# A change to a kernel

A Trainium2 kernel in raw Bass. Each change is traced through the code before it is run; then its result is given, and at the end why.

## The inputs

From the reference program:

~~~python
D_MODEL = 1024
BATCH = 1
SEQ = 512
DEPTH = 2
DEC_BATCH = 8
DEC_SEQ = 8
PAST_LEN = 512
PAGE_SIZE = 128
N_MIXERS = 2
N_FOX_LAYERS = (DEPTH + 1) // 2
N_MLSTM_LAYERS = DEPTH // 2
FOX_HEADS = 16
FOX_HEAD_DIM = D_MODEL // FOX_HEADS
FOX_Q_BLOCK = 128
FOX_IN = 3 * D_MODEL + FOX_HEADS
MLSTM_HEADS = 8
MLSTM_DV = D_MODEL // MLSTM_HEADS
MLSTM_DK = MLSTM_DV // 2
MLSTM_CHUNK = 64
MLSTM_IN = 2 * MLSTM_HEADS * MLSTM_DK + 2 * D_MODEL + 2 * MLSTM_HEADS
MOE_GROUPS = 4
MOE_EXPERTS_PER_GROUP = 8
MOE_EXPERTS = MOE_GROUPS * MOE_EXPERTS_PER_GROUP
MOE_TOP_K = 2
MOE_HIDDEN = 256
RMS_EPS = 1e-6
F32 = jnp.float32
kernel_name = 'hybrid_fox_mlstm_hmoe_step'
~~~

The reference program's inputs, by name, type and shape:

~~~text
x_prompt: float32 [1, 512, 1024]
x_sample: float32 [8, 8, 1024]
cache_k: float32 [1, 40, 128, 16, 64]
cache_v: float32 [1, 40, 128, 16, 64]
cache_logf: float32 [1, 40, 128, 16]
page_table: int32 [8, 4]
state_C: float32 [1, 8, 8, 64, 128]
state_n: float32 [1, 8, 8, 64]
state_m: float32 [1, 8, 8]
norm_mix: float32 [2, 1024]
norm_ffn: float32 [2, 1024]
norm_final: float32 [1024]
fox_w_in: float32 [1, 1024, 3088]
fox_b_f: float32 [1, 16]
fox_w_out: float32 [1, 1024, 1024]
mlstm_w_in: float32 [1, 1024, 3088]
mlstm_b_i: float32 [1, 8]
mlstm_b_f: float32 [1, 8]
mlstm_head_norm: float32 [1, 8, 128]
mlstm_w_out: float32 [1, 1024, 1024]
moe_w_group: float32 [2, 1024, 4]
moe_b_group: float32 [2, 4]
moe_w_router: float32 [2, 1024, 32]
moe_b_router: float32 [2, 32]
moe_w_gate: float32 [2, 32, 1024, 256]
moe_w_up: float32 [2, 32, 1024, 256]
moe_w_down: float32 [2, 32, 256, 1024]
~~~

## The kernel

This version passes the check below. Parts that the changes do not touch are left out, as marked.

~~~python
from contextlib import ExitStack
import numpy as np
import concourse.bass as bass
from concourse import mybir
F32 = mybir.dt.float32
I32 = mybir.dt.int32
U32 = mybir.dt.uint32
ALU = mybir.AluOpType
ACT = mybir.ActivationFunctionType
AX = mybir.AxisListType.X
P = 128
D = 1024
KC = D // P
PROMPT, SB, SS = 512, 8, 8
SAMP = SB * SS
NT = PROMPT // P + 1
TOK = PROMPT + SAMP
ROWS = [P] * (NT - 1) + [SAMP]
FH, FD = 16, 64
PAIRS = FH // 2
PAGE, NPAGE = 128, 4
PAST = PAGE * NPAGE
MH, MK, MV = 8, 64, 128
MPAIRS = MH // 2
GROUPS, PER, EXP, HID = 4, 8, 32, 256
# ... lines 26 to 39 left out
OFFSET, CW = {}, 0
# ... lines 41 to 43 left out
LATER = [sum(PROMPT - k * P for k in range(t)) for t in range(NT)]
# ... lines 45 to 48 left out
FOX_AT, FOX_W = {}, 0
# ... lines 50 to 79 left out
    def __init__(self, eng, sem, base=0):
        self.eng, self.sem, self.base, self.n = eng, sem, base, 0
# ... lines 82 to 89 left out
def trunk(nc, i, o):
    with ExitStack() as ctx:
        def lasting(name):
            return ctx.enter_context(nc.semaphore(name))
# ... lines 94 to 96 left out
        def sem(name):
            while len(taken) <= len(phases):
                taken.append([])
            taken[len(phases)].append(name)
            return sets[len(phases) % 2][len(taken[len(phases)]) - 1]
        def sb(name, shape, dt=F32, where=ctx):
            return where.enter_context(nc.sbuf_tensor(name, shape, dt))
        ps = ctx.enter_context(nc.psum_tensor("ps", [P, 8, 512], F32))
# ... lines 105 to 114 left out
        turned = sb("turned", [P, KC, TOK])
# ... lines 116 to 119 left out
        half = sb("half", [P, 1])
        share = [sb(f"share{j}", [P, NT]) for j in range(2)]
        def const(name, p=P):
            at, w = OFFSET[name]
            return cst[0:p, at:at + w]
        ident = const("ident")
        passed = lasting("passed")
# ... lines 127 to 136 stand in the diff
        def log_sigmoid_act(act, neg_abs, e, u, lnu, bent, rounded, logged):
            act.wait_ge(bent, 1)
# ... lines 139 to 153 left out
        def fox():
            dx = ExitStack()
            pages = sb("pages", [1, SB * NPAGE], I32, where=dx)
            arena = sb("fox_arena", [P, FOX_W], where=dx)
            def part(name, w=None):
                at, full = FOX_AT[name]
                return arena[:, at:at + (w or full)]
            qT = part("qT").rearrange("p (c t) -> p c t", c=PAIRS)
            kT = part("kT").rearrange("p (c t) -> p c t", c=PAIRS)
            v = part("v").rearrange("p (n d) -> p n d", n=NT)
            tri = part("tri").rearrange("p (u h k) -> p u h k", u=2, h=2)
            fox_project(pages, arena, qT, kT, v, tri)
# ... lines 166 to 172 stand in the diff
                         negc_dram[2 * p:2 * p + 2, 0:n].unsqueeze(0).broadcast_to([P, 2, n])).then_inc(landed, 16)
        def mask_rows(pool, tri, p, t, masked):
            own = tri[:, (p + 1) % 2, :, TRI[t] + t * P:TRI[t] + (t + 1) * P]
            pool.tensor_tensor(own, own, const("neg_causal").unsqueeze(1).broadcast_to([P, 2, P]), ALU.add).then_inc(masked, 1)
        def fox_project(pages, arena, qT, kT, v, tri):
            L = NT - 1
            HT = TOK // 2
# ... lines 180 to 182 left out
            knat = rows
            late = FOX_AT["kpg"][0]
            wblk = arena[:, late:late + 3 * KC * 512].rearrange("p (r c n) -> p r c n", r=3, c=KC)
# ... lines 186 to 203 left out
            w_in = [sem(f"fw_in{s}") for s in range(3)]
# ... lines 205 to 208 left out
            past_in, past_turned, past_kept = lasting("past_in"), sem("past_turned"), sem("past_kept")
# ... lines 210 to 213 left out
            w_view = i["fox_w_in"][0].rearrange("(p c) n -> p c n", c=KC)
            BLOCKS = (2, 3, 4, 5, 0, 1)
            def load_gain(eng, layer, k, landed):
                g = i["norm_ffn" if k else "norm_mix"]
                eng.dma_start(gains[:, 2 * layer + k, :], g[layer, :].rearrange("(p c) -> p c", c=KC)).then_inc(landed, 16)
# ... lines 219 to 316 left out
            def pe_(pe):
# ... lines 318 to 347 left out
                for m in range(2 * L):
                    blk, n = divmod(m, L)
# ... lines 350 to 379 left out
            def keep_values(eng, m):
                who = m % 2
                if m < 2 * L:
                    blk, n = divmod(m, L)
                    eng.wait_ge(v_done, m + 1)
                    dst, src = v[:, n, blk * 512:blk * 512 + 512], ps[:, m % 4, :]
                else:
                    blk = m - 2 * L
# ... lines 388 to 393 left out
            def act_(act):
# ... lines 395 to 409 left out
                for g in range(PAIRS):
                    act.wait_ge(q_done, g + 1)
                    bank = 2 * ((g + 2) % 4)
# ... lines 413 to 475 left out
        def fox_attention(part, qT, kT, v, pages, w0):
# ... lines 477 to 506 left out
            masked, s_done, m_done = sem("pa_masked"), sem("pa_s_done"), sem("pa_m_done")
# ... lines 508 to 511 left out
            k_in, v_in = [sem(f"dk_in{u}") for u in range(RING)], [lasting(f"dv_in{u}") for u in range(RING)]
# ... lines 513 to 520 left out
            def sp_(sp):
# ... lines 522 to 544 left out
                sp.wait_ge(s_done, STEPS)
                sp.wait_ge(dec_own, PREP)
                keys_in(2)
                for b in range(2, SB):
                    if b + 1 < SB:
                        sp.wait_ge(kt_done, PAIRS * (b - 1))
# ... lines 551 to 557 stand in the diff
                sp.wait_ge(do_done, SB - 1)
                for c in range(2, 6):
                    w_chunk(c)
                sp.wait_ge(dtopped, SB)
                w_chunk(6)
                w_chunk(7)
                sp.wait_ge(kt_done, PAIRS * SB)
                for n in range(NT - 1):
                    sp.dma_start(x[:, n, :], i["x_prompt"][0, n * P:(n + 1) * P, :]).then_inc(x_again, 16)
            def pool_(pool):
# ... lines 568 to 579 left out
                for h in range(2):
                    r = slice(h * FD, (h + 1) * FD)
                    for j in range(2):
                        at = 16 * j + 8 * h
# ... lines 584 to 591 left out
                for b in range(SB):
# ... lines 593 to 598 left out
                    if b == 1:
                        pool.wait_ge(s_done, STEPS)
# ... lines 601 to 670 left out
            def d_scores(pe, b):
# ... lines 672 to 679 left out
                for bank, keys in ((4, KT_), (5, kS)):
                    for j in range(2):
                        for g in range(4):
                            p = 2 * g + j
                            mm = pe.matmul(ps[32 * g:32 * g + 32, bank, 0:keys.shape[2]], qbd[:, b, p, :], keys[:, p, :],
                                           start=(j == 0), stop=(j == 1))
                mm.then_inc(ds_done, 1)
            def d_turn_out(pe, b):
                pe.wait_ge(do_kept, b + 1)
                for t in range(2):
                    mm = pe.transpose(ps[:, 6, t * P:(1 + t) * P], d_o[:, t * P:(t + 1) * P], ident)
                mm.then_inc(dot_done, 1)
            def pe_(pe):
# ... lines 693 to 704 left out
                for b in range(SB + 1):
                    if 0 < b < SB:
                        pe.wait_ge(k_in[b % RING], 64 * (b // RING + 1))
                        d_turn_keys(pe, b, range(0, 4))
                    if b:
                        d_turn_weights(pe, b - 1)
                    if b < SB:
                        d_turn_keys(pe, b, range(4, PAIRS))
                    if b:
                        d_values(pe, b - 1)
                    if b < SB:
                        d_scores(pe, b)
                    if b:
                        d_turn_out(pe, b - 1)
            def keep_turned(eng, s, h):
                p, t = divmod(s, QT_)
                eng.wait_ge(t_done, 2 * s + h + 1)
                if p and t == 0:
                    eng.wait_ge(pv_done, p)
# ... lines 724 to 779 left out
            def dve_(dve):
# ... lines 781 to 863 left out
                    if b < SB:
                        d_maximum(b)
# ... lines 866 to 881 stand in the diff
            sg, hid = spare[:, 4 * D:4 * D + HID], spare[:, 4 * D + HID:4 * D + 2 * HID]
            wr = sb(tag + "wr", [P, KC, SLOT], where=mx)
            lb = sb(tag + "lb", [P, 1], where=mx)
            lT = sb(tag + "lT", [P, NT * P], where=mx)
            oh = lT[:, 0:2 * NT * EXP].rearrange("p (j n e) -> p j n e", j=2, n=NT)
            et = lT[0:1, 0:MORE * EXP].rearrange("p (m e) -> p m e", e=EXP)
            s5 = {n: sb(tag + n, [P, NT], where=mx) for n in ("gmax", "pg", "v1", "v2", "ex", "den", "gtop")}
            s10 = {n: sb(tag + n, [P, 2, NT], where=mx) for n in ("top", "r", "dd", "fl", "g", "md", "tl")}
# ... lines 890 to 900 left out
            tilesel = sb(tag + "tilesel", [P, 2 * NT, 2, EXP], where=mx)
            more_sel = tilesel[:, :, :, 0:MORE]
            more_hit = wr[:].rearrange("p c s -> p (c s)")[:, 0:2 * NT * MORE].rearrange("p (k t) -> p k t", t=MORE)
            row = sb(tag + "row", [P, 2, STATIC], U32, where=mx)
            more_row = sb(tag + "more_row", [P, 2, MORE // 2], U32, where=mx)
            held = [gu[n // 4][:].rearrange("p h k c n -> p (h k c n)")[:, n % 4 * 2 * D:(n % 4 + 1) * 2 * D] for n in range(NT)]
            back.append(held)
# ... lines 908 to 914 stand in the diff
            cleared_, wr_in, lg_done, lT_kept, lg_turned = (sem(tag + "cleared"), sem(tag + "wr_in"), sem(tag + "lg_done"),
# ... lines 916 to 919 left out
            scattered = lasting(tag + "scattered")
            gu_in, down_in = [sem(tag + f"gu_in{s}") for s in range(SLOTS)], [sem(tag + f"down_in{s}") for s in range(SLOTS)]
            x_in = [lasting(tag + f"x_in{u}") for u in range(2)]
# ... lines 923 to 929 left out
            more_w, more_x = sem(tag + "more_w"), lasting(tag + "more_x")
# ... lines 931 to 934 left out
            def load_gate_up(sp, p):
                for half in range(2):
                    for k, name in enumerate(("moe_w_gate", "moe_w_up")):
                        sp.dma_start(gu[p % SLOTS][:, half, k],
                                     i[name][layer, 2 * p + half].rearrange("(p c) n -> p c n", c=KC)).then_inc(gu_in[p % SLOTS], 16)
            def load_gate_up_part(sp, p, u):
                cs = slice(u * KC // 2, (u + 1) * KC // 2)
                for half in range(2):
                    for k, name in enumerate(("moe_w_gate", "moe_w_up")):
                        sp.dma_start(gu[p % SLOTS][:, half, k, cs, :],
                                     i[name][layer, 2 * p + half].rearrange("(p c) n -> p c n", c=KC)[:, cs, :]).then_inc(fine_in[p][u], 16)
            def wait_gate_up(pe, p, c):
# ... lines 947 to 949 left out
                elif c == 0:
                    pe.wait_ge(gu_in[p % SLOTS], 64 * sum(q not in FINE for q in range(p % SLOTS, p + 1, SLOTS)))
            def load_down(sp, p):
                for half in range(2):
                    sp.dma_start(wd[p % SLOTS][:, half],
                                 i["moe_w_down"][layer, 2 * p + half].rearrange("(p c) n -> p c n", c=2)).then_inc(down_in[p % SLOTS], 16)
            def keep_row_tile(sp, n):
# ... lines 957 to 965 stand in the diff
                sp.dma_start(lb[GROUPS:LG, :], i["moe_b_router"][layer:layer + 1, :].rearrange("a n -> n a"), allow_slow_non_contiguous=True).then_inc(wr_in, 16)
# ... lines 967 to 978 left out
                for p in range(SLOTS, STATIC + 1):
                    if p in FINE:
                        for u in range(2):
                            sp.wait_ge(gu_half if p == SLOTS and u == 0 else gu_done, p - SLOTS + 1)
                            load_gate_up_part(sp, p, u)
                    elif p < STATIC:
                        sp.wait_ge(gu_done, p - SLOTS + 1)
                        load_gate_up(sp, p)
                    if p > SLOTS:
                        sp.wait_ge(y_done, p - SLOTS)
                        load_down(sp, p - 1)
                if layer == 1:
                    sp.wait_ge(gu_done, STATIC - 1)
                    sp.dma_start(last_gain[1], i["norm_final"].rearrange("(a d) -> a d", a=1).broadcast_to([P, D])).then_inc(gl_in, 16)
# ... lines 993 to 1004 left out
            def late_(sp):
                sp.wait_ge(scattered, 1)
                for n in range(NT):
                    sp.dma_start(held[n][0:ROWS[n], :], y_dram[2 * n * P:2 * (n * P + ROWS[n]), :].rearrange("(p j) d -> p (j d)", j=2)
                                 ).then_inc(back_in[layer][n], 16)
            def rows_of(k, p):
                return row[:, k, p:p + 1] if p < STATIC else more_row[:, k, p - STATIC:p - STATIC + 1]
            def gather(pool, p, s, landed):
                pool.indirect_dma_start(xg[:, s, :], None, h_dram[layer], bass.IndirectOffsetOnAxis(ap=rows_of(0, p), axis=0),
                                        bounds_check=TOK - 1, oob_is_err=False).then_inc(landed, 16)
            def scatter(pool, p, s, landed):
                pool.wait_ge(y_kept_a, p + 1)
                pool.wait_ge(y_kept_v, p + 1)
                pool.indirect_dma_start(y_dram, bass.IndirectOffsetOnAxis(ap=rows_of(1, p), axis=0), y[:, s, :], None,
                                        bounds_check=2 * TOK - 1, oob_is_err=False).then_inc(landed, 16)
            def pool_(pool):
                pool.memset(wr[:], 0.0).then_inc(cleared_, 1)
                pool.memset(lb[:], 0.0).then_inc(cleared_, 1)
# ... lines 1023 to 1039 left out
                with pool.If(live > 0):
                    for q in range(MORE // 2):
                        with pool.If(live > 2 * q):
                            pool.wait_ge(xt_done, STATIC + q)
                            gather(pool, STATIC + q, 0, more_x)
                            scatter(pool, STATIC + q, 0, more_out)
# ... lines 1046 to 1056 stand in the diff
                        if c == KC - 1:
                            mm.then_inc(multiplied, 1)
                pe.wait_ge(added, 1)
                for c in range(KC):
                    for half in range(2):
                        mm = pe.matmul(ps[half * SAMP:(half + 1) * SAMP, half, :], turned[:, c, PROMPT:TOK],
# ... lines 1063 to 1369 left out
            def dve_(dve):
                dve.memset(lT[:, TOK:], 0.0).then_inc(lT_kept, 1)
                dve.memset(both[:, NT, :], 0.0).then_inc(both_ready, 1)
                if layer == 0:
                    dve.wait_ge(x_again, 16 * (NT - 1))
# ... lines 1375 to 1408 left out
            mx.close()
        def combine(dve, layer, n, j, combined):
# ... lines 1411 to 1413 left out
            else:
# ... lines 1415 to 1425 stand in the diff
            m0T = sb("m0T", [MH, SB], where=small)
            gate_rows = rows[0:MH].rearrange("p n d -> p (n d)")
            z, neg_abs, e, u, lnu, ii = (gate_rows[:, n * TOK:(n + 1) * TOK] for n in range(6))
            lf, bb, a, g, negg, m = lnu, z, neg_abs, e, u, lnu
            EXW = 2 * TOK + SAMP + SB
            ex = gate_rows[:, 6 * TOK:6 * TOK + EXW]
            enm, wk = ex[:, 0:TOK], ex[:, TOK:2 * TOK]
            wint, carry = ex[:, 2 * TOK:2 * TOK + SAMP], ex[:, 2 * TOK + SAMP:EXW]
# ... lines 1434 to 1442 left out
            w_in = [sem(f"mw_in{s}") for s in range(3)]
# ... lines 1444 to 1451 left out
            w_view = i["mlstm_w_in"][0].rearrange("(p c) n -> p c n", c=KC)
            GATES = 2 * MH * MK + 2 * D
# ... lines 1454 to 1460 stand in the diff
                sp.dma_start(wg[:, :, 32:32 + MH], w_view[:, :, GATES + MH:GATES + 2 * MH]).then_inc(wg_in, 16)
# ... lines 1462 to 1465 left out
                sp.dma_start(hnorm[:], i["mlstm_head_norm"].rearrange("a h v -> a (h v)").broadcast_to([P, D])
# ... lines 1467 to 1473 left out
                sp.dma_start(negg_dram, negg).then_inc(g_out, 16)
# ... lines 1475 to 1481 left out
                for b in range(SB):
                    sp.dma_start(C[:, b, :, 0:MV], i["state_C"][0, b].rearrange("(p h) d v -> (h d) p v", h=2)).then_inc(c_in, 16)
                sp.wait_ge(g_out, 48)
                sp.wait_ge(g_done, 1)
                sp.dma_start(ws[R], negg_dram[:, PROMPT:TOK].unsqueeze(0).broadcast_to([SAMP, MH, SAMP])).then_inc(gs_in, 16)
# ... lines 1487 to 1493 left out
            def pool_(pool):
# ... lines 1495 to 1505 left out
                for n, r in enumerate(ROWS):
                    if n == L:
                        pool.wait_ge(keyed, L)
                    pool.tensor_tensor(knat[0:r, n, :].rearrange("s (h d) -> s h d", d=MK), knat[0:r, n, :].rearrange("s (h d) -> s h d", d=MK),
                                       nat[0:r, n, 2, :].unsqueeze(2).broadcast_to([r, MH, MK]), ALU.mult).then_inc(keyed, 1)
                pool.wait_ge(keyed, NT)
                for p in range(2):
                    pool.wait_ge(tri_in[p], 16 * (NT - 1))
                    for k in range(NT - 1):
                        mask_gate_rows(pool, tri01[:, p], k, masked)
            def pool_root(pool, n):
                pool.wait_ge(meaned, n + 1)
                pool.tensor_tensor(rstd[:, n:n + 1], ms[:, n:n + 1], const("minus_half")[:, 0:1], ALU.pow).then_inc(rooted, 1)
# ... lines 1519 to 1525 stand in the diff
                r = ROWS[n]
                if n >= 2:
                    pe.wait_ge(kn_kept, n - 1)
                for p in range(MPAIRS):
                    mm = pe.transpose(ps[0:r, 6 + n % 2, p * P:(p + 1) * P], kT[:, p, n * P:n * P + r], ident)
# ... lines 1531 to 1545 left out
            def sample_scores(pe):
                pe.wait_ge(nat_kept, 3)
                pe.wait_ge(qs_ready, 1)
                for h in range(MH):
                    r = slice((h % 2) * MK, (h % 2 + 1) * MK)
                    mm = pe.matmul(ps[R, 6 + h % 2, (h // 2) * SAMP:(h // 2 + 1) * SAMP], kT[r, h // 2, PROMPT:TOK],
                                   qT[r, h // 2, PROMPT:TOK], start=True, stop=True)
                mm.then_inc(ss_done, 1)
            def wide(pe, first, done, kept):
                for m in range(2 * L):
                    blk, n = divmod(m, L)
                    k = first + blk
                    if n == 0:
                        pe.wait_ge(w_in[k % 3], 16 * (k // 3 + 1))
# ... lines 1560 to 1566 stand in the diff
                        turn_keys(pe, m - 1)
                    if first == 2 and m == 2 * L - 1:
                        turn_gates(pe)
                    if first == 4 and m == 1:
                        sample_scores(pe)
# ... lines 1572 to 1578 stand in the diff
                    mm = pe.matmul(ps[0:64, 6 + half, 0:HT], wg[:, c, :], turned[:, c, half * HT:(half + 1) * HT],
                                   start=(c == 0), stop=(c == KC - 1))
                if half:
# ... lines 1582 to 1588 stand in the diff
            def flip(pe, n):
                r = ROWS[n]
# ... lines 1591 to 1593 left out
                for c in range(KC):
                    mm = pe.transpose(ps2[:, n % 2, c * P:c * P + r], rows[0:r, n, c:D:KC], ident[0:r, 0:r])
                mm.then_inc(flipped, 1)
            def pe_(pe):
# ... lines 1598 to 1605 left out
                pe.wait_ge(w_in[0], 16)
# ... lines 1607 to 1612 left out
                for g in range(1, 8):
                    k = g // 4
                    if g % 4 == 0:
                        pe.wait_ge(w_in[k], 16)
# ... lines 1617 to 1626 left out
            def act_(act):
# ... lines 1628 to 1634 left out
                for g in range(4):
                    act.wait_ge(k_done, g + 1)
                    bank = 2 * ((g + 2) % 3)
# ... lines 1638 to 1641 left out
                for g in range(4):
                    act.wait_ge(q_done, g + 1)
                    bank = 2 * ((g + 6) % 3)
# ... lines 1645 to 1649 left out
                for m in range(2 * L):
                    blk, n = divmod(m, L)
# ... lines 1652 to 1664 left out
            def dve_(dve):
# ... lines 1666 to 1729 left out
                for k in range(2 * L):
                    blk, n = divmod(k, L)
# ... lines 1732 to 1739 left out
                dve.tensor_copy(carryb[:].rearrange("p c b -> p (c b)"), ps[:, 7, 0:MPAIRS * SB]).then_inc(nat_kept, 1)
# ... lines 1741 to 1747 left out
                for blk in range(2):
                    dve.tensor_copy(vaug[0:SAMP, L, blk * 4:blk * 4 + 4, 0:MV],
                                    ps[blk * SAMP:(blk + 1) * SAMP, 4 + blk, :].rearrange("p (h v) -> p h v", v=MV)).then_inc(v_kept, 1)
                dve.wait_ge(hn_in, 16)
                for k in range(2 * L):
                    blk, n = divmod(k, L)
                    dve.wait_ge(o_kept, k + 1)
                    part = og[:, n, blk * 512:blk * 512 + 512]
                    dve.tensor_tensor(part, part, hnorm[:, blk * 512:blk * 512 + 512], ALU.mult).then_inc(gated, 1)
                    if k == 4:
                        dve.wait_ge(ss_done, 1)
                        dve.wait_ge(gs_exped, 1)
                        for odd in range(2):
                            ch.step(dve.tensor_tensor(ws[R, odd:MH:2, :], ws[R, odd:MH:2, :],
                                                      ps[R, 6 + odd, 0:MPAIRS * SAMP].rearrange("p (h t) -> p h t", t=SAMP), ALU.mult))
                for blk in range(2):
                    dve.wait_ge(o_kept, 2 * L + blk + 1)
                    part = og[0:SAMP, L, blk * 512:blk * 512 + 512]
                    dve.tensor_tensor(part, part, hnorm[0:SAMP, blk * 512:blk * 512 + 512], ALU.mult).then_inc(gated, 1)
                ch.wait()
# ... lines 1768 to 1775 stand in the diff
            nat = sb("nat", [P, NT, 4, MH], where=mx)
            carryb = sb("carryb", [P, MPAIRS, SB], where=mx)
            C = sb("Cs", [P, SB, MPAIRS, MV + 1], where=mx)
            qs = sb("mqs", [P, MPAIRS, SAMP], where=mx)
            ws = sb("mws", [P, MH, SAMP], where=mx)
# ... lines 1781 to 1791 stand in the diff
                         negg_dram[2 * p:2 * p + 2, k * P:PROMPT].unsqueeze(0).broadcast_to([P, 2, n])).then_inc(landed, 16)
# ... lines 1793 to 1799 stand in the diff
            A = MV + 1
# ... lines 1801 to 1818 stand in the diff
                                                                    sem("m2_og"), sem("m2_st"))
            meaned, f_done, f_kept = sem("m2_meaned"), sem("m2_flipped"), sem("m2_f_kept")
            cp_done, cp_kept, nn_ready, nn_turned, nn_kept = (sem("m2_cp"), sem("m2_cp_kept"), sem("m2_nn"), sem("m2_nn_turned"),
                                                              sem("m2_nn_kept"))
            qm_zero, qm_ready, intra_done, nd_done, own = sem("s_qm_zero"), sem("s_qm"), sem("s_intra"), sem("s_nd"), sem("m2_own")
# ... lines 1824 to 1829 stand in the diff
            def sp_(sp):
                for p in (2, 3):
# ... lines 1832 to 1845 stand in the diff
                pool.tensor_scalar(kwm[:, b % 2, :], knat[R, L, :], const("same", SAMP)[:, b:b + 1], None, ALU.mult
                                   ).then_inc(kwm_ready, 1)
            def scale_state(pool, b):
                pool.tensor_tensor(C[:, b, :, 0:MV], C[:, b, :, 0:MV], carryb[:, :, b:b + 1].broadcast_to([P, MPAIRS, MV]), ALU.mult
                                   ).then_inc(c_scaled, 1)
            def pair_masks(pool, p):
                pool.wait_ge(tri_in[p - 2], 16 * KT)
                for k in range(KT):
                    mask_gate_rows(pool, tri[p], k, masked)
            def root_pair(pool, p):
                pool.wait_ge(sq_done, 2 * p + 2)
                pool.tensor_scalar(ss[:, 1, p], ss[:, 0, p], 1.0 / MV, EPS, ALU.mult, ALU.add).then_inc(meaned, 1)
# ... lines 1858 to 1861 left out
                pool.tensor_tensor(by_row(staged[:, p % 2]),
                                   og[:, 0:KT, 2 * p * MV:2 * (p + 1) * MV].rearrange("p t (h v) -> p t h v", h=2),
                                   ss[:, 2, p].unsqueeze(3).broadcast_to([P, KT, 2, MV]), ALU.mult).then_inc(og_ready, 1)
            def root_samples(pool):
                pool.wait_ge(ssq_done, 1)
                pool.tensor_scalar(sss[:, 1], sss[:, 0], 1.0 / MV, EPS, ALU.mult, ALU.add).then_inc(smeaned, 1)
                pool.wait_ge(smeaned, 1)
                pool.tensor_tensor(sss[:, 2], sss[:, 1], const("minus_half", SAMP)[:, 0:MH], ALU.pow).then_inc(srooted, 1)
                pool.wait_ge(srooted, 1)
                pool.tensor_tensor(staged[R, 1].rearrange("p (h v) -> p h v", v=MV), og[R, L, :].rearrange("p (h v) -> p h v", v=MV),
                                   sss[:, 2].unsqueeze(2).broadcast_to([SAMP, MH, MV]), ALU.mult).then_inc(sog_ready, 1)
            def pool_(pool):
                pool.memset(qm[:], 0.0).then_inc(qm_zero, 1)
                pool.wait_ge(qm_zero, 1)
                for p in range(MPAIRS):
                    flat = qm[:, p].rearrange("d b t -> d (b t)")
                    dst = bass.AP(flat.tensor, flat.offset, [flat.ap[0], [SAMP + SS, SB], [1, SS]])
                    pool.tensor_copy(dst, qs[:, p, :].rearrange("d (b s) -> d b s", s=SS)).then_inc(qm_ready, 1)
                pair_masks(pool, 2)
                pool.wait_ge(masked, KT)
# ... lines 1882 to 1884 left out
                pool.wait_ge(nd_done, 2)
# ... lines 1886 to 1904 left out
            def scores(pe, p, k, bank):
                n = PROMPT - k * P
                for h in range(2):
                    r = slice(h * MK, (h + 1) * MK)
                    at = 256 if k == 3 else 0
# ... lines 1910 to 1912 left out
            def score_steps(pe, p, step):
                if step == 0 and p:
                    pe.wait_ge(w_ready, PER_PAIR * p)
                if step == 1 and p:
# ... lines 1917 to 1919 left out
                    if p >= 3:
                        pe.wait_ge(f_kept, p - 2)
                if step == 2:
                    pe.wait_ge(w_ready, PER_PAIR * p + 2)
# ... lines 1924 to 1929 stand in the diff
                    pe.wait_ge(h_ready, 2 * (p - 1) + h + 1)
# ... lines 1931 to 1933 left out
                for t in range(KT):
                    if t == 3 and (p or h):
                        pe.wait_ge(h_ready, 2 * p + h)
                    out = ps[:, 5, h * A:(h + 1) * A] if t == 3 else ps[:, 4 + 2 * h, t * A:(t + 1) * A]
                    for k in range(t + 1):
                        at = LATER[k] + (t - k) * P
                        mm = pe.matmul(out, tri[p][:, h, at:at + P], vaug[:, k, 2 * p + h, :], start=(k == 0), stop=(k == t))
                mm.then_inc(v_done, 1)
            def add_outer(pe, b):
# ... lines 1943 to 1952 left out
                mm.then_inc(dc_done, 1)
            def flip(pe, p):
# ... lines 1955 to 1957 left out
                else:
                    pe.wait_ge(f_kept, p)
# ... lines 1960 to 1977 left out
            def inter(pe, j):
# ... lines 1979 to 1983 left out
                mm.then_inc(nd_done, 1)
# ... lines 1985 to 1990 left out
            def pe_(pe):
# ... lines 1992 to 1999 left out
                pe.wait_ge(nd_done, 1)
# ... lines 2001 to 2010 left out
                pe.transpose(ps[0:NN, 7, 0:P], nn[:], ident).then_inc(nn_turned, 1)
                for p in range(1, MPAIRS + 1):
# ... lines 2013 to 2021 left out
                    if p == 1:
# ... lines 2023 to 2029 stand in the diff
                        act.wait_ge(masked, KT * (p - 2) + k + 1)
                    for h in range(2):
                        seg = tri[p][:, h, LATER[k]:LATER[k + 1]]
                        act.activation(seg, seg, ACT.Exp, bias=nat[:, k, 0, 2 * p + h:2 * p + h + 1]).then_inc(e_ready, 1)
            def squares(act, p, h):
                act.wait_ge(h_ready, 2 * p + h + 1)
# ... lines 2036 to 2042 left out
            def keep_flipped(act, p):
                act.wait_ge(f_done, p + 1)
                act.activation(turned[:, 2 * p:2 * p + 2, 0:PROMPT], ps[:, 2:4, :], ACT.Copy).then_inc(f_kept, 1)
            def act_(act):
# ... lines 2047 to 2057 left out
                act.activation(n_rows[:], ps[0:NN, 7, 0:P], ACT.Copy).then_inc(nn_kept, 1)
# ... lines 2059 to 2072 left out
            def weigh(dve, p, step):
                bank, n = (0, 2, 0)[step], (512, 384, 384)[step]
# ... lines 2075 to 2113 left out
            def add_state(dve, b):
                dve.wait_ge(dc_done, b + 1)
# ... lines 2116 to 2118 left out
            def stage(dve, p):
                dve.wait_ge(og_ready, p + 1)
                dve.wait_ge(h_ready, 2 * p + 2)
# ... lines 2122 to 2150 left out
            phases.append(dict(sp=sp_, pool=pool_, pe=pe_, act=act_, dve=dve_, clears="sp"))
            ms_.close()
# ... lines 2153 to 2159 stand in the diff
                                                            sem("f_ended"), sem("y_final"))
            def sp_(sp):
# ... lines 2162 to 2174 left out
            def mean(dve, n):
                dve.wait_ge(squared, n + 1)
                dve.tensor_scalar(ms[:, n:n + 1], sq[:, n:n + 1], 1.0 / D, EPS, ALU.mult, ALU.add).then_inc(meaned, 1)
# ... lines 2178 to 2247 left out
~~~

## The check

Each version is built for the chip and then run in the instruction-level simulator with its race detector on. The run must end, and the outputs must be finite and agree with the reference within bounds. A version can fail by a data race, a semaphore race, a deadlock, NaN or inf, wrong values, a read of memory that it has not written, or a refusal by the build. The simulator fills memory that was never written with NaN and refuses most reads of bytes that still belong to an earlier tile.

## Change 1, to the kernel above

~~~diff
--- before.py
+++ after.py
@@ -127,10 +127,11 @@
         def alone(eng):
             eng.sem_inc(passed, 1)
         back_in = [[lasting(f"back_in{layer}_{n}") for n in range(NT)] for layer in range(2)]
-        w0_in, x_again = [lasting(f"w0_in{c}") for c in range(KC)], lasting("x_again")
+        out_in, x_again = [lasting(f"out_in{c}") for c in range(KC)], lasting("x_again")
         W0_AT = 2 * 8 * D - SB * NPAGE
         back = []
         gl_in, last_gain = lasting("gl_in"), []
+        BEGUN = (0, 2)
         def idle_products(pe, count, bank):
             for _ in range(count):
                 pe.matmul(ps[:, bank, :], ident, const("ones")[:, 0:512], start=True, stop=True)
@@ -166,7 +167,7 @@
             w0 = arena[:, W0_AT:W0_AT + KC * D].rearrange("p (c d) -> p c d", d=D)
             fox_attention(part, qT, kT, v, pages, w0)
             dx.close()
-            out_and_experts(0, i["fox_w_out"][0], w0)
+            out_and_experts(0, w0)
         def tri_rows(sp, tri, p, t, landed):
             n = (t + 1) * P
             sp.dma_start(tri[:, (p + 1) % 2, :, TRI[t]:TRI[t] + n],
@@ -551,7 +552,7 @@
                         keys_in(b + 1)
                     past_rows(b)
                 def w_chunk(c):
-                    sp.dma_start(w0[:, c, :], i["fox_w_out"][0][c * P:(c + 1) * P, :]).then_inc(w0_in[c], 16)
+                    sp.dma_start(w0[:, c, :], i["fox_w_out"][0][c * P:(c + 1) * P, :]).then_inc(out_in[c], 16)
                 sp.wait_ge(kt_done, PAIRS * (SB - 1))
                 w_chunk(0)
                 w_chunk(1)
@@ -866,16 +867,15 @@
                 d_place(SB - 1)
             phases.append(dict(sp=sp_, pool=pool_, pe=pe_, act=act_, dve=dve_))
             pa.close()
-        def out_and_experts(layer, w_dram, w_early=None):
+        def out_and_experts(layer, w):
             tag = f"moe{layer}_"
             mx = ExitStack()
             gain = gains[:, 2 * layer + 1, :]
             L = NT - 1
             SLOTS = 3
-            gu = [sb(tag + f"gu{s}", [P, 2, 2, KC, HID], where=mx) for s in range(SLOTS)]
+            gu = {s: sb(tag + f"gu{s}", [P, 2, 2, KC, HID], where=mx) for s in ((2, 0, 1) if layer else (0, 1, 2))}
             wd = [sb(tag + f"wd{s}", [P, 2, 2, D], where=mx) for s in range(SLOTS - 1)]
             wd.append(rows[:, 0:4, :].rearrange("p (h m) d -> p h m d", h=2))
-            w = w_early if w_early is not None else gu[2][:].rearrange("p h k c n -> p (h k c n)").rearrange("p (c d) -> p c d", d=D)
             xT = rows[:, L, :].rearrange("p (c t) -> p c t", t=P)
             spare = turned[:].rearrange("p c t -> p (c t)")
             xg, y = (spare[:, k * D:(k + 2) * D].rearrange("p (s d) -> p s d", s=2) for k in (0, 2))
@@ -908,7 +908,6 @@
             last_gain.append(gu[1][:].rearrange("p h k c n -> p (h k c n)")[:, 2 * D:3 * D])
             ef = sb(tag + "ef", [1, MORE + 1], where=mx)
             ctl = sb(tag + "ctl", [1, MORE + 1], I32, where=mx)
-            w_in = [sem(tag + f"w_in{c}") for c in range(KC)] if layer else w0_in
             multiplied, added = sem(tag + "multiplied"), sem(tag + "added")
             squared, meaned, rooted = sem(tag + "squared"), sem(tag + "meaned"), sem(tag + "rooted")
             scaled, flipped, gained, kept = sem(tag + "scaled"), sem(tag + "flipped"), sem(tag + "gained"), sem(tag + "kept")
@@ -957,9 +956,6 @@
                 sp.wait_ge(scaled, n + 1)
                 sp.dma_start(h_dram[layer][n * P:n * P + ROWS[n], :], rows[0:ROWS[n], n, :]).then_inc(kept, 16)
             def sp_(sp):
-                for c in range(KC if layer else 0):
-                    sp.dma_start(w[:, c, :], w_dram[c * P:(c + 1) * P, :]).then_inc(w_in[c], 16)
-                sp.wait_ge(cleared_, 2)
                 sp.dma_start(wr[:, :, 0:GROUPS], i["moe_w_group"][layer].rearrange("(p c) n -> p c n", c=KC)).then_inc(wr_in, 16)
                 sp.dma_start(wr[:, :, GROUPS:LG], i["moe_w_router"][layer].rearrange("(p c) n -> p c n", c=KC)).then_inc(wr_in, 16)
                 sp.dma_start(lb[0:GROUPS, :], i["moe_b_group"][layer:layer + 1, :].rearrange("a n -> n a"), allow_slow_non_contiguous=True).then_inc(wr_in, 16)
@@ -1046,11 +1042,11 @@
                             pool.wait_ge(more_out, 16 * q + 16)
                 pool.sem_inc(scattered, 1)
             def multiply_out(pe):
-                if layer:
-                    idle_products(pe, 4, 0)
                 for c in range(KC):
-                    pe.wait_ge(w_in[c], 16)
+                    pe.wait_ge(out_in[c], 16 * (layer + 1))
                     for n in range(L):
+                        if layer and n in BEGUN and c < KC // 2:
+                            continue
                         for half in range(2):
                             mm = pe.matmul(ps[:, 2 * n + half, :], turned[:, c, n * P:(n + 1) * P],
                                            w[:, c, half * 512:half * 512 + 512], start=(c == 0), stop=(c == KC - 1))
@@ -1415,11 +1411,12 @@
                 dve.wait_ge(back_in[layer][n], 16)
             dve.scalar_tensor_tensor(x[0:r, n, :], back[layer][n][0:r, j * D:(j + 1) * D], share[j][0:r, n:n + 1], x[0:r, n, :], ALU.mult, ALU.add
                                      ).then_inc(combined, 1)
-        def mlstm_project(qT, kT, knat, vaug, og, nat, carryb, C, qs, ws, tri01, negg_dram, small):
+        def mlstm_project(qT, kT, knat, vaug, og, nat, carryb, C, qs, ws, tri01, negg_dram, small, zone):
             L = NT - 1
             HT = TOK // 2
             hnorm = sb("hnorm", [P, D], where=small)
-            wblk = sb("mwblk", [P, 3, KC, 512], where=small)
+            wfirst = sb("mwblk", [P, 2, KC, 512], where=small)
+            wblk = [wfirst[:, 0], wfirst[:, 1], zone.rearrange("p (c n) -> p c n", c=KC)]
             wg = ws
             bi = sb("mbi", [MH, 1], where=small)
             bf = sb("mbf", [MH, 1], where=small)
@@ -1454,7 +1451,7 @@
             BLOCKS = (1, 0, 2, 3, 4, 5)
             def load_block(sp, k):
                 b = BLOCKS[k]
-                sp.dma_start(wblk[:, k % 3], w_view[:, :, b * 512:b * 512 + 512]).then_inc(w_in[k % 3], 16)
+                sp.dma_start(wblk[k % 3], w_view[:, :, b * 512:b * 512 + 512]).then_inc(w_in[k % 3], 16)
             def sp_(sp):
                 sp.wait_ge(wg_zero, 1)
                 sp.dma_start(wg[:, :, 0:MH], w_view[:, :, GATES:GATES + MH]).then_inc(wg_in, 16)
@@ -1519,7 +1516,7 @@
             def narrow(pe, g, k, bank, done):
                 for c in range(KC):
                     for half in range(2):
-                        mm = pe.matmul(ps[:, bank + half, 0:HT], wblk[:, k % 3, c, g * P:(g + 1) * P],
+                        mm = pe.matmul(ps[:, bank + half, 0:HT], wblk[k % 3][:, c, g * P:(g + 1) * P],
                                        turned[:, c, half * HT:(half + 1) * HT], start=(c == 0), stop=(c == KC - 1))
                 mm.then_inc(done, 1)
             def turn_keys(pe, n):
@@ -1560,7 +1557,7 @@
                     if m >= 4:
                         pe.wait_ge(kept, m - 3)
                     for c in range(KC):
-                        mm = pe.matmul(ps[:, m % 4, :], turned[:, c, n * P:(n + 1) * P], wblk[:, k % 3, c, :],
+                        mm = pe.matmul(ps[:, m % 4, :], turned[:, c, n * P:(n + 1) * P], wblk[k % 3][:, c, :],
                                        start=(c == 0), stop=(c == KC - 1))
                     mm.then_inc(done, 1)
                     if first == 2 and 1 <= m <= NT:
@@ -1572,7 +1569,7 @@
                 for c in range(KC):
                     for blk in range(2):
                         mm = pe.matmul(ps[blk * SAMP:(blk + 1) * SAMP, 4 + blk, :], turned[:, c, PROMPT:TOK],
-                                       wblk[:, (first + blk) % 3, c, :], start=(c == 0), stop=(c == KC - 1))
+                                       wblk[(first + blk) % 3][:, c, :], start=(c == 0), stop=(c == KC - 1))
                 mm.then_inc(done, 1)
             def gates_half(pe, half):
                 for c in range(KC):
@@ -1582,7 +1579,7 @@
                     mm.then_inc(g_done, 1)
             def first_half(pe, half, chunks):
                 for c in chunks:
-                    mm = pe.matmul(ps[:, 4 + half, 0:HT], wblk[:, 0, c, 0:P], turned[:, c, half * HT:(half + 1) * HT],
+                    mm = pe.matmul(ps[:, 4 + half, 0:HT], wblk[0][:, c, 0:P], turned[:, c, half * HT:(half + 1) * HT],
                                    start=(c == 0), stop=(c == KC - 1))
                 if half and c == KC - 1:
                     mm.then_inc(k_done, 1)
@@ -1768,8 +1765,12 @@
             phases.append(dict(sp=sp_, pool=pool_, pe=pe_, act=act_, dve=dve_, clears="act"))
         def mlstm():
             mx = ExitStack()
-            qT = sb("mqT", [P, MPAIRS, TOK], where=mx)
-            kT = sb("mkT", [P, MPAIRS, TOK], where=mx)
+            QW, ZONE = MPAIRS * TOK, KC * 512
+            arena = sb("m_arena", [P, 2 * QW + ZONE], where=mx)
+            qT = arena[:, 0:QW].rearrange("p (c t) -> p c t", t=TOK)
+            kT = arena[:, QW:2 * QW].rearrange("p (c t) -> p c t", t=TOK)
+            zone = arena[:, 2 * QW:2 * QW + ZONE]
+            w1 = arena[:, 0:KC * D].rearrange("p (c d) -> p c d", d=D)
             knat = sb("mknat", [P, NT, MH * MK], where=mx)
             vaug = sb("vaug", [P, NT, MH, MV + 1], where=mx)
             og = sb("og", [P, NT, D], where=mx)
@@ -1781,11 +1782,11 @@
             tri01 = rows[:].rearrange("p n d -> p (n d)").rearrange("p (u h k) -> p u h k", u=2, h=2)
             negg_dram = nc.dram_tensor("negg_rows", (MH, TOK), F32, kind="Internal").ap()
             small = ExitStack()
-            mlstm_project(qT, kT, knat, vaug, og, nat, carryb, C, qs, ws, tri01, negg_dram, small)
+            mlstm_project(qT, kT, knat, vaug, og, nat, carryb, C, qs, ws, tri01, negg_dram, small, zone)
             small.close()
-            mlstm_cells(qT, kT, knat, vaug, og, nat, carryb, C, qs, ws, tri01, negg_dram)
+            mlstm_cells(qT, kT, knat, vaug, og, nat, carryb, C, qs, ws, tri01, negg_dram, zone, w1)
             mx.close()
-            out_and_experts(1, i["mlstm_w_out"][0])
+            out_and_experts(1, w1)
         def gate_rows_in(sp, tri, p, k, negg_dram, landed):
             n = PROMPT - k * P
             sp.dma_start(tri[:, :, LATER[k]:LATER[k] + n],
@@ -1793,7 +1794,7 @@
         def mask_gate_rows(pool, tri, k, masked):
             own = tri[:, :, LATER[k]:LATER[k] + P]
             pool.tensor_tensor(own, own, const("neg_causal_t").unsqueeze(1).broadcast_to([P, 2, P]), ALU.add).then_inc(masked, 1)
-        def mlstm_cells(qT, kT, knat, vaug, og, nat, carryb, C, qs, ws, tri01, negg_dram):
+        def mlstm_cells(qT, kT, knat, vaug, og, nat, carryb, C, qs, ws, tri01, negg_dram, zone, w1):
             ms_ = ExitStack()
             KT = NT - 1
             L = NT - 1
@@ -1801,18 +1802,22 @@
             R = slice(0, SAMP)
             tri23 = sb("mtri23", [P, 2, 2, LATER[KT]], where=ms_)
             tri = [tri01[:, 0], tri01[:, 1], tri23[:, 0], tri23[:, 1]]
-            qm = sb("qm", [P, MPAIRS, SB, SAMP], where=ms_)
-            cp = sb("cp", [P, MPAIRS, A], where=ms_)
+            NN = (SB + 1) * MPAIRS
+            places, at = {}, 0
+            for name, width in (("qm", MPAIRS * SB * SAMP), ("kwm", 2 * MH * MK), ("cp", MPAIRS * A), ("dn", 3 * MPAIRS * 2 * KT),
+                                ("ss", 3 * MPAIRS * KT * 2), ("sdn", 24), ("sss", 3 * MH), ("nn", NN), ("n_rows", P)):
+                places[name] = zone[:, at:at + width]
+                at += width
+            qm = places["qm"].rearrange("p (c b t) -> p c b t", c=MPAIRS, b=SB)
+            cp = places["cp"].rearrange("p (c a) -> p c a", a=A)
             hb = sb("mhb", [P, 2, KT * 2 * MV], where=ms_)
             staged = sb("mstaged", [P, 2, KT * 2 * MV], where=ms_)
-            kwm = sb("kwm", [SAMP, 2, MH * MK], where=ms_)
-            dn = sb("mdn", [P, 3, MPAIRS, 2, KT], where=ms_)
-            ss = sb("mss", [P, 3, MPAIRS, KT, 2], where=ms_)
-            sdn = sb("msdn", [SAMP, 3, 2, 2, 2], where=ms_)
-            sss = sb("msss", [SAMP, 3, MH], where=ms_)
-            NN = (SB + 1) * MPAIRS
-            nn = sb("mnn", [P, NN], where=ms_)
-            n_rows = sb("mn_rows", [NN, P], where=ms_)
+            kwm = places["kwm"][0:SAMP].rearrange("p (u n) -> p u n", u=2)
+            dn = places["dn"].rearrange("p (k c h t) -> p k c h t", k=3, c=MPAIRS, h=2)
+            ss = places["ss"].rearrange("p (k c t h) -> p k c t h", k=3, c=MPAIRS, h=2)
+            sdn = places["sdn"][0:SAMP].rearrange("p (k c r j) -> p k c r j", k=3, c=2, r=2)
+            sss = places["sss"][0:SAMP].rearrange("p (k h) -> p k h", k=3)
+            nn, n_rows = places["nn"], places["n_rows"][0:NN]
             tri_in, masked = [sem(f"mtri_in{p}") for p in (2, 3)], sem("m2_masked")
             s_done, e_ready, w_ready = sem("m2_s"), sem("m2_e"), sem("m2_w")
             v_done, h_ready, sq_done, rooted, og_ready, st_ready = (sem("m2_v"), sem("m2_h"), sem("m2_sq"), sem("m2_rooted"),
@@ -1824,6 +1829,7 @@
             sh_ready, ssq_done, smeaned, srooted, sog_ready, sst_ready, sf_done, sf_kept = (
                 sem("s_h"), sem("s_sq"), sem("s_meaned"), sem("s_rooted"), sem("s_og"), sem("s_st"), sem("s_flipped"), sem("s_f_kept"))
             kwm_ready, c_scaled, dc_done, dc_added, c_out = sem("s_kwm"), sem("s_scaled"), sem("s_dc"), sem("s_dc_added"), sem("s_c_out")
+            cp_out = sem("s_cp_out")
             PER_PAIR = 6
             def by_row(ap):
                 return ap.rearrange("p (t h v) -> p t h v", t=KT, h=2)
@@ -1832,14 +1838,27 @@
                     for k in range(KT):
                         gate_rows_in(sp, tri[p], p, k, negg_dram, tri_in[p - 2])
                 sp.wait_ge(cp_kept, 1)
-                sp.dma_start(o["C_prompt"].rearrange("a b (p h) d v -> (h d) (a b p) v", h=2), cp[:, :, 0:MV]).then_inc(c_out, 16)
+                sp.dma_start(o["C_prompt"].rearrange("a b (p h) d v -> (h d) (a b p) v", h=2), cp[:, :, 0:MV]).then_inc(cp_out, 16)
                 sp.wait_ge(nn_kept, 1)
                 sp.dma_start(o["n_sample"][0].rearrange("b (p h) d -> (b p) (h d)", h=2), n_rows[0:SB * MPAIRS, :]).then_inc(c_out, 16)
                 sp.dma_start(o["n_prompt"].rearrange("a b (p h) d -> (a b p) (h d)", h=2), n_rows[SB * MPAIRS:NN, :]).then_inc(c_out, 16)
+                def w_chunk(c):
+                    sp.dma_start(w1[:, c, :], i["mlstm_w_out"][0][c * P:(c + 1) * P, :]).then_inc(out_in[c], 16)
                 for b in range(SB):
+                    if b == 4:
+                        sp.wait_ge(nd_done, 2)
+                        sp.wait_ge(s_done, 3 * MPAIRS)
+                        for c in range(6):
+                            w_chunk(c)
+                    if b == SB - 1:
+                        sp.wait_ge(dc_done, SB - 1)
+                        w_chunk(6)
+                        sp.wait_ge(cp_out, 16)
+                        sp.wait_ge(dc_done, SB)
+                        w_chunk(7)
                     sp.wait_ge(dc_added, b + 1)
                     sp.dma_start(o["C_sample"][0, b].rearrange("(p h) d v -> (h d) p v", h=2), C[:, b, :, 0:MV]).then_inc(c_out, 16)
-                sp.wait_ge(c_out, 16 * (SB + 3))
+                sp.wait_ge(c_out, 16 * (SB + 2))
             def key_rows(pool, b):
                 if b >= 2:
                     pool.wait_ge(dc_done, b - 1)
@@ -1924,6 +1943,12 @@
                     scores(pe, p, 2, 0)
                 mm = scores(pe, p, (0, 1, 3)[step], (0, 2, 0)[step])
                 mm.then_inc(s_done, 1)
+            def project_tile(pe, n):
+                for c in range(KC // 2):
+                    pe.wait_ge(out_in[c], 32)
+                    for half in range(2):
+                        pe.matmul(ps[:, 2 * n + half, :], turned[:, c, n * P:(n + 1) * P], w1[:, c, half * 512:half * 512 + 512],
+                                  start=(c == 0), stop=False)
             def values(pe, p, h):
                 pe.wait_ge(w_ready, PER_PAIR * (p + 1))
                 if p:
@@ -2023,7 +2048,11 @@
                         flip_samples(pe)
                     else:
                         flip(pe, p - 2)
+                pe.wait_ge(f_kept, 2)
+                project_tile(pe, BEGUN[0])
                 flip(pe, MPAIRS - 1)
+                pe.wait_ge(h_ready, 2 * MPAIRS)
+                project_tile(pe, BEGUN[1])
             def exps(act, p, ks):
                 for k in ks:
                     if p >= 2:
@@ -2153,7 +2182,7 @@
         def finish():
             fin = ExitStack()
             L = NT - 1
-            sb("f_held", [P, 2 * NT + 1, D], where=fin)
+            sb("f_held", [P, KC + 2 * NT + 1, D], where=fin)
             gl = last_gain[1]
             combined = sem("f_combined")
             squared, meaned, rooted, ended, y_out = (sem("f_squared"), sem("f_meaned"), sem("f_rooted"),
~~~

### Trace

1. The hunks in the diff's order.
   - `w0_in` becomes `out_in`, and `BEGUN = (0, 2)` appears.
   - `out_and_experts` takes `w` itself, both from the fox call and in its signature.
   - `w_chunk` in fox increments `out_in[c]`.
   - `gu` becomes a dict allocated in the order 2, 0, 1 for layer 1, and the alias of `w` to `gu[2]` goes.
   - The local `w_in` goes.
   - In the expert `sp_`, the weight loads and `sp.wait_ge(cleared_, 2)` go.
   - `multiply_out` drops its idle products, waits `16 * (layer + 1)`, and skips c < 4 for tiles 0 and 2 in layer 1.
   - `mlstm_project` uses `wfirst` plus `zone` as its three block slots.
   - `mlstm` gets `m_arena` holding `qT`, `kT`, `zone` and the overlay `w1`.
   - `mlstm_cells` places `qm`, `kwm`, `cp` and others in `zone`.
   - A `cp_out` semaphore is added, with six early chunk loads and two later ones.
   - `project_tile` is added on the PE, for tiles 0 and 2.
   - `f_held` grows by KC rows.

2. `out_in` values. The semaphores are `lasting`. Fox adds 16 per chunk, so layer 0 waits 16. The cells add 16 more, so layer 1 and `project_tile` wait 32. c = 0 goes 16 then 32, and c = 7 goes 16 then 32. One DMA per semaphore is in flight at a time, since layer 0 waits for its 16. The counts agree.

3. Does `w` land where the new tiles expect? `gu[2]` holds 2\*2\*8\*256 = 8192 words. `w1` is `arena[:, 0:8192]` of an arena that is the first allocation in `mlstm`, and `gu[2]` is the first allocation in layer 1. Both start at the same address. In layer 0, `pages` takes 32 words and `W0_AT` is 16384 - 32, so `w0` starts 16384 words up, which is `gu[2]` after two tiles. Placement closes.

4. The zone widths: `qm` 2048, `kwm` 1024, `cp` 516, `dn` 96, `ss` 96, `sdn` 24, `sss` 24, `nn` 36, `n_rows` 128. The sum is 3992, within ZONE = 4096. The arena is 2\*2304 + 4096 = 8704 words, so `w1` fits in it.

5. Do the early chunks overwrite live bytes? The zone begins at word 4608.
   - Chunks 0 to 3 cover words 0 to 4095, in `qT` and `kT`. Chunk 4 takes the end of `kT` and `qm` words 0 to 511, and chunk 5 takes `qm` 512 to 1535. SP first waits `nd_done` 2 and `s_done` 12, which is three steps for each of four pairs, so the prompt scores have ended. The body of `inter` is left out, but its last matmul increments `nd_done`.
   - Chunk 6 covers zone words 1536 to 2559: the last of `qm` and `kwm` slot 0. Slot 0 is last used by b = 6, and `dc_done` 7 covers it.
   - Chunk 7 covers 2560 to 3583: `kwm` slot 1 and nearly all of `cp`. It waits `dc_done` 8 and `cp_out` 16. `cp_out` has a single incrementer, so 16 means the store has landed. These overlays close.

6. The final count: `c_out` receives two n stores and eight C stores, which is 10 times 16, and the wait is `16 * (SB + 2)`. It matches.

7. `project_tile` reads chunks 0 to 3 of `turned`. `keep_flipped` writes `2 * p:2 * p + 2`, so pairs 0 and 1 give chunks 0 to 3, and `pe.wait_ge(f_kept, 2)` covers them. Tile 0 writes banks 0 and 1, tile 2 writes banks 4 and 5. `start` is true at c = 0 only, and layer 1 resumes at c = 4 with `start` false. The Trainium skill's PSUM page says the bits persist until a later `first_mm` matmul clears them, and nothing printed for those banks comes between. Tile 2 waits `h_ready` 8. Some other users of these banks are in omitted lines, so no finding rests there.

8. The removed wait in the expert phase. Before the change SP ran `sp.wait_ge(cleared_, 2)` before its first `wr` load. The pool still begins with `pool.memset(wr[:], 0.0).then_inc(cleared_, 1)` and `pool.memset(lb[:], 0.0).then_inc(cleared_, 1)`. After the change SP's first instruction of the phase is `sp.dma_start(wr[:, :, 0:GROUPS], ...)`, followed by `wr[:, :, GROUPS:LG]`, `lb[0:GROUPS, :]` and `lb[GROUPS:LG, :]`.

9. Does anything else order these? The memset covers all of `wr`, the loaded columns 0:GROUPS and GROUPS:LG included, and the memset of `lb` covers rows 0 to LG. The writers are the pool engine and a DMA queued by SP. The Trainium skill's overview says each engine has its own instruction stream and that they synchronize only through semaphores. A phase start may order both engines after the previous phase, but it leaves the memset and the load side by side within the new one. A wait on `cleared_` by another engine in the omitted lines could not hold back SP's loads, which are first in its stream. The diff adds no wait in front of them.

10. Could the removed loads have been the only reason for the wait? No: for layer 0 `range(KC if layer else 0)` was empty, and the wait stood directly before the `wr` loads. Its whole effect was to place the zeroing first. In layer 0 the pair is already unordered: if the memset lands late, router weights become zeros; if early, the values are right. Either way the two writes have no order, on every schedule.

11. `wblk` as a Python list: `wblk[k % 3][:, c, g * P:(g + 1) * P]` keeps shapes [P, 128], and `load_block` writes [P, KC, 512] into each. Block slot 2 in `zone` is used only in the project phase, and the zone's other users start in the next phase. `f_held` grows to 19\*4 KiB = 76 KiB; it keeps `gl` (in `gu[1]`) below later allocations. In layer 1 `gu[1]` now ends at 96 KiB, and `last_gain[1]` sits in 64 + 8 to 64 + 12 KiB from the base. The held rows lie in `gu` slots also below 96 KiB, and they are read through `back`; f_held of 76 KiB covers the gain's 76 KiB end exactly. This closes.

12. Weighing. The overlays and counts close, and the riskiest new accesses among them are covered by `dc_done` and `cp_out`. The removed `cleared_` wait leaves two writers of `wr` and of `lb` unordered in layer 0, before the mLSTM phases begin. The forecast is a data race reported between the pool memset and SP's router load.

Verdict before the run: it fails with a data race (chance of passing: 4 in 100).

### Result

The version failed with a data race.

~~~text
RaceCondition: Single-core race (core 0)
WRITE(moe0_wr) without proper synchronization with prior op WRITE(moe0_wr) that updates set0_10 to 16, but this WRITE only waited on set0_10 >= 0 since its last clear or decrement (5 increments before that are not counted). The prior op is SDMA packets on HWDGE queue of SP (qSPDynamicHW) engines 0,1,2,3,4,5,6,7,8,9,10,11,12,13,14,15 (#111 on engine 0).
Prior Instruction I-638 :  SP DMACopy out=[dt.float32@moe0_wr_set:[[512, 128], [64, 8], [1, 4]]] in=[dt.float32@in_moe_w_group_set:[[4, 1024], [1, 1], [1, 4]]] queue=qSPDynamicHW mode=Copy oob_is_err=True cce_op=AluOpType.bypass single_packet=False ant_dge_precooked=False  update:S[set0_10]+=16
Current Instruction I-5615 :  PL Memset out=[dt.float32@moe0_wr_set:[[512, 128], [1, 512]]] mode=Const constant=0  update:S[set0_9]++1
~~~

## Trying a fix

Steps 8 to 10 found this fault. I-638 is SP's load of `wr[:, :, 0:GROUPS]`, which adds 16 to `set0_10`; I-5615 is pool's memset of `moe0_wr`, which waited only on `set0_10 >= 0`. The deleted `sp.wait_ge(cleared_, 2)` has to return before the first load.

~~~diff
--- before.py
+++ after.py
@@ -957,4 +957,5 @@
                 sp.dma_start(h_dram[layer][n * P:n * P + ROWS[n], :], rows[0:ROWS[n], n, :]).then_inc(kept, 16)
             def sp_(sp):
+                sp.wait_ge(cleared_, 2)
                 sp.dma_start(wr[:, :, 0:GROUPS], i["moe_w_group"][layer].rearrange("(p c) n -> p c n", c=KC)).then_inc(wr_in, 16)
                 sp.dma_start(wr[:, :, GROUPS:LG], i["moe_w_router"][layer].rearrange("(p c) n -> p c n", c=KC)).then_inc(wr_in, 16)
~~~

The two memsets bring `cleared_` to 2 before SP loads either `wr` or `lb`, in both layers. The pool does them first, so no cycle of waits appears, and the early weight loads stay in the cells. The remaining risk is a hidden fault: `zone` now overlies words 4608 to 8703, where layer 0's `held` tiles 2 to 4 lie, and the order of the slot 2 load rests on omitted lines. Bank users in the cells are partly omitted too. Chance of passing: 80 in 100.

The patched version passed the check.

The run passed, so the restored wait cures the fault in the simulator; the patched version was not run on a chip. It puts both memsets before the loads of `wr` and of `lb`, in both layers, with no more order than the kernel had before the change. Nothing of the early weight loads is given up. The pass shows no fault from the forecast's `zone` overlay, but its ordering lines are left out, and no run tested the other hunks alone.

## Why change 1 failed

The deciding rule is the one that step 9 names: engines synchronize only through semaphores, and unsynced concurrent access to the same memory is a real hazard. Before the change the wait on `cleared_` supplied that order for `wr` and `lb`. Each memset adds 1, so 2 means that both have completed, and the skill's GPSIMD page counts a write as complete when its data has landed.

A chip is exposed too: a late memset would zero the loaded group columns. The resulting values were not run.

The trace in hindsight. The forecast before the first run was right. Steps 8 and 9 decided it, by setting Pool's `memset(wr[:])` beside SP's unguarded first load. Recounted, the zone sum of 3992 words, chunk 7 at zone words 2560 to 3583, the `c_out` total of 160 and the 76 KiB of `f_held` all hold. Step 5 leaned on the left-out body of `inter`, and step 7 on left-out users of the banks. The trace did not set `zone` against layer 0's `held` tiles, which the try's forecast did.

To carry over. When a block of loads is deleted, check each wait deleted with it against the instructions that followed it, here a zeroing memset on another engine and the DMA that overwrites part of the same buffer.
